# A change to a kernel

A Trainium2 kernel in Tile. Each change is traced through the code before it is run; then its result is given, and at the end why.

## The inputs

From the reference program:

~~~python
D_MODEL = 1024
BATCH = 1
SEQ = 256
DEPTH = 1
DEC_BATCH = 1
DEC_SEQ = 1024
PAST_LEN = 128
HEAD_DIM = 64
A_HEADS = 8
A_KV_HEADS = 2
A_WINDOW = 128
B_GROUPS = ((128, 1), (512, 4), (2048, 16))
B_HEADS_PER_GROUP = 4
B_HEADS = B_HEADS_PER_GROUP * len(B_GROUPS)
N_BIAS_HEADS = A_HEADS + B_HEADS
REL_BUCKETS = 32
REL_MAX_DISTANCE = 1024
D_FF = 4 * D_MODEL
A_Q = A_HEADS * HEAD_DIM
A_KV = A_KV_HEADS * HEAD_DIM
B_W = B_HEADS * HEAD_DIM
B_OUT = B_HEADS_PER_GROUP * HEAD_DIM
IN_COLS = A_Q + 2 * A_KV + 3 * B_W + 2 * D_MODEL
RMS_EPS = 1e-6
NEG_INF = -1e30
kernel_name = 'hybrid_gated_window_dilated_encoder'
_drawn_inputs = setup_inputs
def setup_inputs(seed: int = 0) -> dict:
    key = jax.random.key(seed)
    ks = jax.random.split(key, 14)
    def nrm(k, shape, scale):
        return scale * jax.random.normal(k, shape, jnp.float32)
    return {
        'x_prompt': nrm(ks[0], (BATCH, SEQ, D_MODEL), 1.0),
        'x_sample': nrm(ks[1], (DEC_BATCH, DEC_SEQ, D_MODEL), 1.0),
        'rel_bias': nrm(ks[2], (REL_BUCKETS, N_BIAS_HEADS), 0.5),
        'g_mix': 1.0 + nrm(ks[3], (DEPTH, D_MODEL), 0.05),
        'w_in': nrm(ks[4], (DEPTH, D_MODEL, IN_COLS), D_MODEL ** -0.5),
        'b_gate': nrm(ks[5], (DEPTH, 2 * D_MODEL), 0.1),
        'w_branch_a': nrm(ks[6], (DEPTH, A_Q, D_MODEL), A_Q ** -0.5),
        'w_branch_b': nrm(ks[7], (DEPTH, B_OUT, D_MODEL), B_OUT ** -0.5),
        'w_out': nrm(ks[8], (DEPTH, D_MODEL, D_MODEL), D_MODEL ** -0.5),
        'attn_sink': nrm(ks[9], (DEPTH, A_HEADS), 0.5),
        'g_mlp': 1.0 + nrm(ks[10], (DEPTH, D_MODEL), 0.05),
        'w_up': nrm(ks[11], (DEPTH, D_MODEL, D_FF), D_MODEL ** -0.5),
        'w_down': nrm(ks[12], (DEPTH, D_FF, D_MODEL), D_FF ** -0.5),
        'g_final': 1.0 + nrm(ks[13], (D_MODEL,), 0.05),
    }
def setup_inputs(seed=0):
    import zlib
    import numpy as np
    out = dict(_drawn_inputs(seed))
    spreads = {}
    factors = {'g_mix': 6.058, 'b_gate': 8.0, 'attn_sink': 8.0, 'g_mlp': 4.64}
    for name, (base, spread) in spreads.items():
        noise = np.random.default_rng([zlib.crc32(name.encode()), seed]).standard_normal(out[name].shape)
        drawn = base * np.exp(spread * noise) if base else spread * noise
        out[name] = __import__('jax').numpy.asarray(drawn.astype(out[name].dtype))
    for name, factor in factors.items():
        out[name] = (out[name] * factor).astype(out[name].dtype)
    return out
~~~

## The kernel

This version passes the check below. Parts that the changes do not touch are left out, as marked.

~~~python
from contextlib import ExitStack
import numpy as np
import concourse.bass as bass
import concourse.tile as tile
from concourse import mybir
from concourse._compat import with_exitstack
from concourse.masks import make_identity
F32 = mybir.dt.float32
F32R = mybir.dt.float32r
AF = mybir.ActivationFunctionType
ALU = mybir.AluOpType
P = 128
D = 1024
KC = D // P
# ... lines 15 to 27 left out
N_M, N_Q, N_W, N_Z = 33, 8, 10, 3
# ... lines 29 to 41 left out
def _constants():
# ... lines 43 to 45 left out
    for step, window, same, _, _, length, zero in LINES:
# ... lines 47 to 52 left out
        hots.append((np.arange(BUCKETS + 1)[:, None] == b).astype(np.float32))
    return np.concatenate(hots, axis=1)
def _bands(start, length):
    tiles = []
    for i in range(length // P - 1):
        a = start + P * i
        tiles.append(([(0, P, a + 64, a)], 2 * P, 0))
    e = start + length
    tiles.append(([(0, 64, start, start), (64, 64, e - 64, e - P)], P, 64))
    return tiles
# ... lines 63 to 77 left out
):
# ... lines 79 to 92 left out
    small = ctx.enter_context(tc.tile_pool(name="small", bufs=4))
    slots = ctx.enter_context(tc.tile_pool(name="slots", bufs=N_M))
    psum = ctx.enter_context(tc.tile_pool(name="psum", bufs=1, space=PSUM))
    narrow, narrows = ExitStack(), []
    def slot(name, shape=(P, D), dt=F32):
        return slots.tile(list(shape), dt, name=name, tag="m", bufs=N_M)
    def wslot(name, shape=(P, D), dt=F32):
        return slots.tile(list(shape), dt, name=name, tag="w", bufs=N_W)
    def qslot(name, shape, dt=F32):
        return narrows[0].tile(list(shape), dt, name=name, tag="q", bufs=N_Q)
    def bank(tag, name=None):
        return psum.tile([P, 512], F32, name=name or tag, tag=tag, bufs={"mm": 3, "sc": 2, "pt": 2, "pv": 1}[tag])
# ... lines 105 to 129 left out
        def at(self, k, t0, n, nk=1):
# ... lines 131 to 140 left out
    def mm3(ps, pairs):
        seq = [x for (lh, ll), (rh, rl) in pairs for x in ((ll, rh), (lh, rl), (lh, rh))]
        for i, (a, b) in enumerate(seq):
# ... lines 144 to 146 left out
    def run(gen):
        for _ in gen:
            pass
    specs, ready = [], []
    def spec_cols(src, c):
        specs.append((src[:, :, c : c + P], (P, KC, P), wslot))
    for c in PLAIN:
        spec_cols(w_in3, OFF_G + P * c)
    for c in range(0, KC, 4):
        specs.append((w_b3[:, :, P * c : P * c + 4 * P], (P, 2, 4 * P), wslot))
    for c in range(0, KC, 2):
        specs.append((w_a3[:, :, P * c : P * c + 2 * P], (P, 4, 2 * P), wslot))
    n_out = len(specs)
    for h in range(2):
        for i in range(4):
            specs.append((w_out3[:, 2 * i : 2 * i + 2, 512 * h : 512 * h + 512], (P, 2, 512), wslot))
    specs[n_out + 2] = specs[n_out + 2][:2] + (slot,)
    taken, raws = [0], []
    def fetch():
        src, shape, _ = specs[len(raws)]
        raws.append(wslot("raw", shape))
        nc.sync.dma_start(raws[-1], src)
    def prepare_steps():
        i = len(ready)
        while len(raws) <= i:
            fetch()
        _, shape, make = specs[i]
        hi, lo = make("whi", shape, F32R), make("wlo", shape, F32R)
        ready.append((hi, lo))
        nc.scalar.activation(hi, raws[i], AF.Copy)
        yield
        nc.vector.tensor_tensor(lo, raws[i], hi.bitcast(F32), op=ALU.subtract)
    def prepare():
        for _ in prepare_steps():
            pass
    def weight(ahead=None):
        i = taken[0]
        taken[0] += 1
        while len(ready) < min(len(specs), i + 1 + (AHEAD if ahead is None else ahead)):
            prepare()
        while len(raws) < min(len(PLAIN), len(ready) + 1):
            fetch()
        return ready[i]
    ident = const.tile([P, P], F32, name="ident")
    make_identity(nc, ident)
    eps = const.tile([P, 1], F32, name="eps")
    nc.vector.memset(eps, EPS)
    bg = const.tile([P, 2 * KC], F32, name="bg")
    nsink = const.tile([P, AH], F32, name="nsink")
    tab = const.tile([P, P], F32, name="tab")
    nc.gpsimd.memset(tab, 0.0)
    nm_a = const.tile([P, AH, NT], F32, name="nm_a")
    l_a = const.tile([P, AH, NT], F32, name="l_a")
    flip = [0]
    def copy(out, in_, scale=None):
        flip[0] ^= 1
        if flip[0]:
            nc.scalar.activation(out, in_, AF.Copy, scale=1.0 if scale is None else scale)
        elif scale is None:
            nc.vector.tensor_copy(out, in_)
        else:
            nc.vector.tensor_scalar(out, in_, scale, None, op0=ALU.mult)
    NH = AH + 3 * BH
    scr_b = [dram.tile([T, 2, ROW], F32, name=f"scr_b{g}_") for g in range(3)]
    scr_o = [dram.tile([P, AH * HD], F32, name=f"scr_o{t}") for t in range(NT)]
    scr_x = [dram.tile([P, D], F32, name=f"scr_x{t}") for t in range(NT)]
    scr_u = [dram.tile([P, 7, 4, TH], F32, name=f"scr_u{g}") for g in range(FF // P // 8)]
    lines = {}
    def toeplitz(i, cols, first, lo):
        a = lines[i][:, :, :]
        n, length, zero = LINES[i][4:]
        return bass.AP(a.tensor, a.offset + length * lo + zero + first, [[n * length - 1, P], [length, 2], [1, cols]])
    def line(i, make):
        h0, n, length, _ = LINES[i][3:]
        first = sum(x[5] for x in LINES[:i])
        hs = make("z")[:, :length]
        nc.gpsimd.memset(hs, 0.0)
        nc.gpsimd.dma_start(hs[: BUCKETS + 1, :], hot[:, first : first + length])
        yield
        yield
        ps = bank("pt", "line")
        nc.tensor.matmul(ps[:, :length], tab, hs, start=True, stop=True)
        ln = make("z")[:NH, :length]
        nc.vector.tensor_copy(ln, ps[:NH, :length])
        d = dram.tile([n, length], F32, name=f"line{i}")
        nc.gpsimd.dma_start(d, ln[h0 : h0 + n, :])
        wide = dram.tile([P, n, length], F32, name=f"wide{i}")
        nc.gpsimd.dma_start(wide, d[:, :].unsqueeze(0).to_broadcast([P, n, length]))
        lines[i] = wide
        yield
    act = [[None, None] for _ in range(7)]
    hp, xn = {}, {}
    def split_steps(hi, lo, src):
        nc.scalar.activation(hi, src, AF.Copy)
        yield
        nc.vector.tensor_tensor(lo, src, hi.bitcast(F32), op=ALU.subtract)
        yield
    def halves(which, raw):
        for i in range(2):
            act[which][i] = slot("chi", (P, 2, 512), F32R), slot("clo", (P, 2, 512), F32R)
            yield from split_steps(*act[which][i], raw[i])
    def steps_of(gen, n):
        for _ in range(n):
            next(gen, None)
    def left(which, k):
        hi, lo = act[which][k // 2]
        return hi[:, k % 2, :], lo[:, k % 2, :]
    def turned(t, tags=("pt", "pt")):
        banks = []
        for h in range(2):
            ps = bank(tags[h], "tr")
            for i in range(4):
                k = 4 * h + i
                nc.tensor.transpose(ps[:, P * i : P * (i + 1)], xn[t][:, P * k : P * (k + 1)], ident)
            banks.append(ps.rearrange("p (i q) -> p i q", i=4))
        del xn[t]
        return banks
    def six(ps, lefts, rights, first, last, mid=None):
        seq = [x for (lh, ll), (rh, rl) in zip(lefts, rights) for x in ((rl, lh), (rh, ll), (rh, lh))]
        for i, (a, b) in enumerate(seq):
            nc.tensor.matmul(ps, a, b, start=first and i == 0, stop=last and i == len(seq) - 1,
                             skip_group_check=True)
            if mid and i == len(seq) // 2 - 1:
                mid()
    def each(part, sub):
        hi, lo = part
        if sub is None:
            return [(hi[:, k, :], lo[:, k, :]) for k in range(KC)]
        if len(hi.shape) == 4:
            return [(hi[:, sub, k, :], lo[:, sub, k, :]) for k in range(4)]
        return [(hi[:, 4 * sub + k, :], lo[:, 4 * sub + k, :]) for k in range(4)]
    def seven(ps, which, right, sub, first=True, last=True, mid=None):
        six(ps, [left(which, k) for k in range(4)], each(right, sub), first, last, mid)
    def prompt(part, tag="pv", mid=None):
        ps = bank(tag)
        lefts = [(hp[k // 4][0][:, k % 4, :], hp[k // 4][1][:, k % 4, :]) for k in range(KC)]
        six(ps[:, :NP], lefts, each(part, None), True, True, mid)
        return ps
    def right_pair(cols, out, make=wslot, halt=False):
        eng = nc.vector if halt else nc.gpsimd
        raw = [make("raw", (P, KC, P)) for _ in range(2)]
        for i in range(2):
            nc.sync.dma_start(raw[i], cols[i])
        yield
        b11, b21, b12, b22 = raw[0][:, :4], raw[0][:, 4:], raw[1][:, :4], raw[1][:, 4:]
        ta, tb = make("ta", (P, 2, 4, P)), make("tb", (P, 2, 4, P))
        eng.tensor_tensor(tb[:, 0], b12, b11, op=ALU.subtract)
        eng.tensor_tensor(ta[:, 1], b22, b12, op=ALU.subtract)
        if halt:
# ... lines 296 to 299 left out
        for src, shape in ((raw[0], (P, KC, P)), (ta, (P, 2, 4, P)), (tb, (P, 2, 4, P)), (raw[1], (P, KC, P))):
            out.append((wslot("whi", shape, F32R), wslot("wlo", shape, F32R)))
# ... lines 302 to 313 left out
    def load_unit(u):
        st = {}
# ... lines 316 to 325 left out
        st["q"] = [Pair(slot("q", (P, NS), F32R), None) for _ in range(2)]
        for h in range(2):
            for a in range(2):
                nc.sync.dma_start(st["q"][h].s[HALVES[a], :].bitcast(F32), scr_qa[u][a, h, :, :NS])
        if u:
            load_prompt(u, st)
# ... lines 332 to 335 left out
        st["k"], st["v"] = shared["k"], shared["v"]
        return st
    def load_prompt(u, st):
        for h in range(2):
            st["q"][h].p = qslot("qp", (P, NP), F32R)
            for a in range(2):
                nc.sync.dma_start(st["q"][h].p[HALVES[a], :].bitcast(F32), scr_qa[u][a, h, :, NS:])
# ... lines 343 to 346 left out
        b = make("bias", (P, 2, 3 * P))
        nc.gpsimd.dma_start(b, toeplitz(0, 3 * P, -P, 2 * u))
        return b
    def load_bias_b(g, i, t, make):
        b = make("bias", (P, 2, 2 * P), n=2)
        if g == 2:
            nc.gpsimd.dma_start(b[:, :, :P], toeplitz(4, P, 0, 2 * i))
            nc.gpsimd.dma_start(b[:, :, P:], toeplitz(5, P, 0, 2 * i))
            return b, b[:, :, :P], b[:, :, P:]
        if t == 0:
            nc.gpsimd.dma_start(b, toeplitz(g + 1, 2 * P, -64, 2 * i))
            return b, None, None
        flat = b[:, :, :P]
        nc.gpsimd.dma_start(flat, toeplitz(3, P, 0, 2 * i))
        return None, flat, flat
    def values_rows(g, i, kt):
        c = (0, 256, 512 + P)[g] + P * i
        if kt >= 8:
            rows = scr_v[NS:, c : c + P]
            return rows[P * (kt - 8) : P * (kt - 7), :] if g == 0 else rows[kt - 8 :: 2, :]
        rows = scr_v[:NS, c : c + P]
        if g == 0:
            return rows[P * kt : P * kt + P, :]
        return rows[kt // 2 :: 4, :][P * (kt % 2) : P * (kt % 2) + P, :] if g == 1 else rows[kt::8, :]
    def batches():
        out = []
        for g in (2, 1, 0):
            for i in range(2):
                tiles = list(enumerate(_group_tiles(g)))
                while tiles:
                    n = 2 if len(tiles) > 1 and all(len(x[0]) == 1 and x[1] == P for _, x in tiles[:2]) else 1
                    out.append((g, i, tiles[:n]))
                    tiles = tiles[n:]
        return out
    BATCHES = batches()
    def attention_b(make):
        steps = [BATCHES[j : j + 2] for j in range(0, len(BATCHES), 2)]
        n = len(steps)
        held, rows, live, bias = {}, {}, {}, {}
        def load(j):
            if j >= n:
                return
            qk = held[j] = make("qk", (P, 2, 4 * P))
            for b, (g, i, tiles) in enumerate(steps[j]):
                o = 0
                for t, (pieces, W, _) in tiles:
                    for a, (p0, m, qa, ka) in enumerate(pieces):
                        nc.sync.dma_start(qk[:, b, o + p0 : o + p0 + m], scr_qb[g][i][:, qa : qa + m])
                        k = o + P + P * a
                        nc.sync.dma_start(qk[:, b, k : k + W], scr_kb[g][i][:, ka : ka + W])
                    o += 2 * P
                    if t == 0 or (g, t) == (1, 8):
                        bias[j, b] = load_bias_b(g, i, t, make)
        def load_v(j):
            if not 0 <= j < n:
                return
            v = rows[j] = make("v", (P, 2, 2, P))
            for b, (g, i, tiles) in enumerate(steps[j]):
                o = 0
                for t, (pieces, W, _) in tiles:
                    for _, _, _, ka in pieces:
                        for k in range(W // P):
                            nc.sync.dma_start(v[:, b, o, :], values_rows(g, i, ka // P + k))
                            o += 1
        def scores(j):
# ... lines 412 to 423 stand in the diff
                        ps, d = banks[h], HALVES[h]
                        for a, (p0, nq, _, _) in enumerate(pieces):
                            q, k = 2 * P * x + p0, 2 * P * x + P + P * a
# ... lines 427 to 444 stand in the diff
            for b, (_, _, tiles) in enumerate(steps[j]):
                ps = bank("pt")
                a = 2 * sum(W // P for _, (_, W, _) in tiles)
                for k in range(a):
                    nc.tensor.transpose(ps[:, P * k : P * k + P],
                                        s[:, b, k % 2, P * (k // 2) : P * (k // 2) + P], ident)
                out.append((ps, a))
# ... lines 452 to 460 stand in the diff
            for b, (g, i, tiles) in enumerate(steps[j]):
                for x, (t, (pieces, W, _)) in enumerate(tiles):
                    for h in range(2):
                        c = P * (2 * b + x) + HD * h
                        for k in range(W // P):
                            for a, r in enumerate(HALVES):
                                nc.tensor.matmul(pv[r, c : c + HD], pt[:, b, 2 * (x + k) + h, r],
                                                 v[:, b, x + a * (len(pieces) - 1) + k, HALVES[h]],
                                                 start=k == 0, stop=k == W // P - 1)
            return pv, st
        def leave(j, pv, st):
            o = make("o", (P, 4, ROW), n=2)
            for b, (g, i, tiles) in enumerate(steps[j]):
                c, nt = 2 * b, len(tiles)
                if b == 0 or nt != len(steps[j][0][2]) or nt == 1:
                    m = 4 if b == 0 and nt == len(steps[j][1][2]) == 2 else nt
                    copy(o[:, c : c + m, : 2 * HD], pv[:, P * c : P * (c + m)].rearrange("p (x c) -> p x c", c=P))
                    nc.gpsimd.tensor_copy(o[:, c : c + m, 2 * HD :], st[:, c : c + m, :])
                for x, (t, (pieces, _, _)) in enumerate(tiles):
                    for p0, nq, qa, _ in pieces:
                        nc.gpsimd.dma_start(scr_b[g][qa : qa + nq, i, :], o[p0 : p0 + nq, c + x, :])
        load(0)
        yield
        for j in range(n + 2):
# ... lines 485 to 503 stand in the diff
        yield
        yield
        unit0 = load_unit(0), load_bias(0, wslot)
        yield
        for i in range(2):
            h21[i] = slot("hhi", (P, 2, 512), F32R), slot("hlo", (P, 2, 512), F32R)
            for j in range(2):
                nc.sync.dma_start(h21[i][j].bitcast(F32), scr_h[i][:, j])
        prepare()
        yield
    unit0 = None
    first_part = ExitStack()
    first_part.enter_context(tc.manual_schedule(engines=ALL))
    h21 = [None, None]
    def home(t, k):
        return (act[A11], act[A12], h21, act[A22])[2 * (t // 4) + k // 4][k % 4 // 2]
    def h_at(k, t0, n):
        if t0 >= NS:
            (hi, lo), c, q = hp[k // 4], k % 4, slice(t0 - NS, t0 - NS + n)
        else:
            (hi, lo), c, q = home(t0 // P, k), k % 2, slice(t0 % 512, t0 % 512 + n)
        return hi[:, c, q], lo[:, c, q]
    with ExitStack() as pre:
        late = pre.enter_context(tc.tile_pool(name="values", bufs=1))
        def own(name, shape, dt=F32, n=1):
            return late.tile(list(shape), dt, name=name, tag=name, bufs=n)
        xs, sds = {}, {}
        gm = slot("gm")
        NV = (512, 384)
        v_raw, v_parts = {}, {}
        def load_x(t):
            xs[t] = slot("xt")
            nc.sync.dma_start(xs[t], x_rows(t))
        def load_v(v, i):
            raw = v_raw[v, i] = slot("vraw", (P, 2, NV[v]))
            ks = slice(2 * i, 2 * i + 2)
            if v == 0:
                nc.sync.dma_start(raw, w_in3[:, ks, OFF_V : OFF_V + 512])
            else:
                nc.sync.dma_start(raw[:, :, :P], w_in3[:, ks, 640 : 640 + P])
                nc.sync.dma_start(raw[:, :, P:], w_in3[:, ks, OFF_V + 512 : OFF_V + 768])
        def split_v(v, i):
            if v == 0:
                hi, lo = wslot("vhi", (P, 2, 512), F32R), wslot("vlo", (P, 2, 512), F32R)
            else:
                hi, lo = own("v2", (P, 2, 384), F32R, 8), own("v2", (P, 2, 384), F32R, 8)
            split(hi, lo, v_raw.pop((v, i)))
            v_parts[v, i] = hi, lo
        def square(t):
            xn[t] = slot("xn")
            ss = small.tile([P, 1], F32, name="ss")
            nc.scalar.activation(xn[t], xs[t], AF.Square, accum_out=ss)
            sds[t] = small.tile([P, 1], F32, name="sd")
            nc.scalar.activation(sds[t], ss, AF.Sqrt, bias=eps, scale=1.0 / D)
        def scale(t):
            rs = small.tile([P, 1], F32, name="rs")
            nc.vector.reciprocal(rs, sds.pop(t))
            nc.vector.scalar_tensor_tensor(xn[t], xs.pop(t), rs, gm, op0=ALU.mult, op1=ALU.mult)
        def two(name):
            return [slot(name, (P, 2, 512)) for _ in range(2)]
        def turn(t):
            if t in (0, 4):
                for x in (act[A11], act[A12]) if t == 0 else (h21, act[A22]):
                    for i in range(2):
                        x[i] = slot("hhi", (P, 2, 512), F32R), slot("hlo", (P, 2, 512), F32R)
# ... lines 569 to 571 left out
            banks = turned(t, ("pt", "sc"))
            yield
            jobs = []
            for h in range(2):
                if t >= 8:
                    cols = slice(P * (t - 8), P * (t - 7))
                    jobs.append((hp[h], cols, banks[h]))
                    continue
                cols = slice(P * (t % 4), P * (t % 4) + P)
                for i in range(2):
                    jobs.append((home(t, 4 * h + 2 * i), cols, banks[h][:, 2 * i : 2 * i + 2, :]))
            for (hi, _), cols, src in jobs:
                nc.scalar.activation(hi[:, :, cols], src, AF.Copy)
            for (hi, lo), cols, src in jobs:
# ... lines 586 to 593 left out
            for i in range(2):
                p0, p1 = (banks[h][:, 2 * i : 2 * i + 2, :] for h in range(2))
# ... lines 596 to 604 left out
        def values(t, v, ps, ks=range(KC)):
            n = NV[v]
            for k in ks:
                lh, ll = h_at(k, P * t, P)
                rh, rl = (x[:, k % 2, :] for x in v_parts[v, k // 2])
                for j, (a, b) in enumerate(((lh, rh), (lh, rl), (ll, rh))):
# ... lines 611 to 622 left out
        load_v(0, 0)
        load_v(0, 1)
        load_x(2)
        load_v(0, 2)
        load_v(0, 3)
# ... lines 628 to 632 left out
        load_v(1, 0)
        load_v(1, 1)
        load_x(6)
        load_x(7)
        load_v(1, 2)
        load_v(1, 3)
        load_x(8)
        load_x(9)
        warm = small.tile([P, 1], F32, name="sd")
# ... lines 642 to 658 left out
        pss = [bank("mm", "v") for _ in range(2)]
# ... lines 660 to 671 left out
        nc.vector.tensor_scalar(nsink, nsink, -1.0, None, op0=ALU.mult)
# ... lines 673 to 676 left out
        for t in range(2, NT):
# ... lines 678 to 690 left out
            ps = bank("mm", "v")
# ... lines 692 to 702 left out
        side = more()
# ... lines 704 to 706 left out
        for t in (4, 5, 6, 7, 8, 9, 0, 1, 2, 3):
            ps = bank("mm", "v")
            values(t, 1, ps)
            steps_of(side, 3)
            evac(t, 1, ps)
        run(side)
    if True:
        both = first_part.enter_context(tc.tile_pool(name="both", bufs=1))
        ticks, stores = [0], []
# ... lines 716 to 718 left out
        def store(dst, src):
            stores.append((ticks[0], dst, src))
        def flush(all_=False):
            while stores and (all_ or stores[0][0] < ticks[0]):
                nc.sync.dma_start(*stores.pop(0)[1:])
        class Rows:
# ... lines 725 to 733 left out
            def sum(self, t0, n, ps, other):
                out, a, b = self.views(t0, n, ps, other)
                nc.vector.scalar_tensor_tensor(out, a, self.scale, b, op0=ALU.mult, op1=ALU.add)
# ... lines 737 to 739 left out
        class Parts:
# ... lines 741 to 747 left out
            def sum(self, t0, n, ps, other):
                nc.vector.scalar_tensor_tensor(other, ps, self.scale, other, op0=ALU.mult, op1=ALU.add)
                split(*self.pieces(t0, n), other)
            def direct(self, t0, n, ps):
                hi, lo = self.pieces(t0, n)
                nc.scalar.activation(hi, ps[:, :n], AF.Copy, scale=self.scale)
                nc.vector.scalar_tensor_tensor(
                    lo, ps[:, :n], self.scale, hi.bitcast(F32), op0=ALU.mult, op1=ALU.subtract)
# ... lines 756 to 758 left out
                self.c = c
            def sum(self, t0, n, ps, other):
                z = stage("z")
                nc.vector.tensor_tensor(z, ps, other, op=ALU.add)
                store(scr_g[self.c][:, t0 : t0 + n], z)
            def direct(self, t0, n, ps):
                z = stage("z")[:, :n]
                nc.scalar.activation(z, ps[:, :n], AF.Copy)
                store(scr_g[self.c][:, t0 : t0 + n], z)
        def out_of(c):
            if c < 512:
                return Parts(scr_qa[c // P], 0.125)
            if c == 512:
                return Parts(scr_ka, 1.0)
            if c >= OFF_G:
                return Gate((c - OFF_G) // P)
            queries = c < OFF_K
            g, i = divmod((c - (OFF_Q if queries else OFF_K)) // P, 2)
            return Rows((scr_qb if queries else scr_kb)[g][i], g, 0.125 if queries else 1.0)
        def pair(b, parts, cols, nxt, hooks, beside):
            one, two = (out_of(c) for c in cols)
            x, y = bank("mm", "x"), bank("mm", "y")
            np_ = []
            nb = right_pair([w_in3[:, :, c : c + P] for c in nxt], np_, halt=True) if nxt else iter(())
            seven(x, A11, parts[0], 0, last=False, mid=beside)
            c1 = stage("c")
            nc.scalar.activation(c1, x, AF.Copy, scale=one.scale)
            steps_of(b, 2)
            beside()
            seven(y, A12, parts[0], 1, mid=beside)
            one.sum(0, 512, y, c1)
            steps_of(b, 2)
            beside()
            pa = prompt(parts[0], "mm", beside)
            next(nb, None)
            next(hooks, None)
            one.direct(NS, NP, pa)
            beside()
            seven(x, S2, parts[1], 0, False, False, beside)
            c2 = stage("c")
            nc.scalar.activation(c2, x, AF.Copy, scale=one.scale)
            steps_of(b, 2)
            beside()
            z = bank("mm", "z")
            seven(z, S3, parts[1], 1, last=False, mid=beside)
            c7 = stage("c")
            nc.scalar.activation(c7, z, AF.Copy, scale=two.scale)
            beside()
            next(hooks, None)
            def halfway():
                beside()
                steps_of(nb, 1)
            seven(x, S1, parts[2], 0, False, False, halfway)
            two.sum(512, 512, x, c7)
            steps_of(nb, 1)
            beside()
            next(hooks, None)
            seven(z, A22, parts[2], 1, False, mid=beside)
            one.sum(512, 512, z, c2)
            steps_of(nb, 2)
            beside()
            next(hooks, None)
            seven(x, S4, parts[3], 1, False, mid=beside)
            two.direct(0, 512, x)
            beside()
# ... lines 824 to 835 stand in the diff
        for j in range(len(PAIRS)):
            if j == len(PAIRS) - 1:
                hooks = entering()
            else:
                hooks = line((4, 5, 2, 3, 1, 0)[j], stage) if j < len(LINES) else iter(())
            b, p = pair(b, p, PAIRS[j], PAIRS[j + 1] if j + 1 < len(PAIRS) else None, hooks, tick)
        run(att_b)
        flush(True)
    first_part.close()
    narrows.append(narrow.enter_context(tc.tile_pool(name="narrows", bufs=N_Q)))
    merged = {}
    if True:
        att_pool = ExitStack()
        att = att_pool.enter_context(tc.tile_pool(name="att", bufs=3))
        def a3(name, shape=(P, 2, 3 * P), n=3, dt=F32):
            return att.tile(list(shape), dt, name=name, tag=name, bufs=n)
        tiles = []
        for t in range(NT):
            s0, m = (0, 8) if t < 8 else (8, 2)
            lo, hi = max(t - 1, s0), min(t + 1, s0 + m - 1)
            tiles.append((lo, P * (hi - lo + 1), P * (lo - t + 1)))
        live, units = {}, {}
        def scores(u, t):
            st, bias = units[u]
            lo, W, c0 = tiles[t]
            s = a3("s")
            m = small.tile([P, 2], F32, name="m", tag="m")
            nm, l = nm_a[:, 2 * u : 2 * u + 2, t], l_a[:, 2 * u : 2 * u + 2, t]
            for h in range(2):
                ps = bank("sc")
                q = st["q"][h][:, P * t : P * t + P]
                nc.tensor.matmul(ps[:, :W], q, st["k"][1][:, P * lo : P * lo + W], start=True, stop=False)
                nc.tensor.matmul(ps[:, :W], q, st["k"][0][:, P * lo : P * lo + W], start=False, stop=True)
                nc.vector.tensor_tensor_reduce(
                    s[:, h, :W], ps[:, :W], bias[:, h, c0 : c0 + W], 1.0, -3.0e38,
                    op0=ALU.add, op1=ALU.max, accum_out=m[:, h : h + 1],
                )
            nc.vector.scalar_tensor_tensor(nm, m, -1.0, nsink[:, 2 * u : 2 * u + 2], op0=ALU.mult, op1=ALU.min)
            for h in range(2):
                nc.scalar.activation(
                    s[:, h, :W], s[:, h, :W], AF.Exp, bias=nm[:, h : h + 1], accum_out=l[:, h : h + 1]
                )
            live[u, t] = s
        def transposes(u, t):
            W = tiles[t][1]
            s = live[u, t]
            pt = a3("pt", (P, 6, P), 2)
            jobs = [(b, h) for b in range(W // P) for h in range(2)]
            banks = []
            for i, (b, h) in enumerate(jobs):
                if i % 4 == 0:
                    banks.append((i, min(len(jobs), i + 4), bank("pt")))
                ps = banks[-1][2]
                nc.tensor.transpose(ps[:, P * (i % 4) : P * (i % 4) + P], s[:, h, P * b : P * b + P], ident)
            for i, e, ps in banks:
                copy(pt[:, i:e, :], ps[:, : P * (e - i)].rearrange("p (i q) -> p i q", q=P))
            live[u, t] = pt
        def values_of(u, t):
            lo, W, _ = tiles[t]
            pt = live.pop((u, t))
            v, rest = units[u][0]["v"]
            pv = bank("pv")
            for h in range(2):
                for b in range(W // P):
                    k = lo + b
                    src = v[:, k, HALVES[u // 2]] if k < 8 else rest[:, k - 8, HALVES[u // 2]]
                    for rows_ in HALVES:
                        nc.tensor.matmul(pv[rows_, HD * h : HD * h + HD], pt[:, 2 * b + h, rows_], src,
                                         start=b == 0, stop=b == W // P - 1)
            o = a3("o", (P, P), 4)
            copy(o, pv[:, :P])
# ... lines 907 to 913 left out
        def logits():
            for c in PLAIN:
                hi, lo = weight()
                for t0, n in BLOCKS[::2] + BLOCKS[1:2]:
                    ps = bank("mm")
# ... lines 919 to 940 left out
        def merge(i, t):
            r = rows_b.pop((i, t))
            nm, ls = r[:, :, :, 2 * HD : 2 * HD + 2], r[:, :, :, 2 * HD + 2 :]
            mm = small.tile([P, 2, 2], F32, name="mm_", tag="m")
            nc.vector.tensor_tensor(mm, nm[:, :, 0], nm[:, :, 1], op=ALU.min)
            nc.vector.tensor_tensor(mm, mm, nm[:, :, 2], op=ALU.min)
            e = small.tile([P, 2, 3, 2], F32, name="e", tag="e", bufs=2)
            nc.vector.tensor_tensor(e, mm.unsqueeze(2).to_broadcast([P, 2, 3, 2]), nm, op=ALU.subtract)
            nc.scalar.activation(e, e, AF.Exp)
            z = small.tile([P, 2, 3, 2], F32, name="z", tag="z", bufs=2)
            nc.vector.tensor_tensor(z, e, ls, op=ALU.mult)
# ... lines 952 to 954 left out
            nc.vector.tensor_tensor(e, e, z[:, :, 0].unsqueeze(2).to_broadcast([P, 2, 3, 2]), op=ALU.mult)
            yield
            for j in range(2):
                o = r[:, j, :, : 2 * HD].rearrange("p g (h d) -> p g h d", h=2)
                nc.vector.tensor_tensor(o, o, e[:, j].unsqueeze(3).to_broadcast([P, 3, 2, HD]), op=ALU.mult)
# ... lines 960 to 966 left out
        def merges_of(seq):
            load_rows(*seq[0])
            for n, x in enumerate(seq):
# ... lines 970 to 975 left out
    if True:
# ... lines 977 to 979 left out
        def turn_merged(t, tag="sc"):
# ... lines 981 to 983 left out
            ps = bank(tag)
# ... lines 985 to 987 left out
            parts = []
            for j in range(2):
                hi, lo = (x.at(j, P * t, P).rearrange("p (q m) -> p q m", m=k) for x in (ob_hi, ob_lo))
                parts.append((hi, lo, ps[:, P * j : P * j + P].rearrange("p (m q) -> p q m", m=k)))
            banks_t["b", t] = parts
            for hi, _, src in parts:
                nc.scalar.activation(hi, src, AF.Copy)
        def low_b(t):
            for hi, lo, src in banks_t.pop(("b", t)):
# ... lines 997 to 1001 left out
        def divide(t):
            o = rows_o[t]
            nc.vector.tensor_tensor(o, o, l_a[:, :, t].unsqueeze(2).to_broadcast([P, AH, HD]), op=ALU.mult)
        def turn_a(t):
# ... lines 1006 to 1008 left out
            o = rows_o.pop(t)
            ps = bank("pt")
# ... lines 1011 to 1015 left out
            parts = [(o_hi.at(k, P * t, P, per), o_lo.at(k, P * t, P, per), p3[:, k : k + per, :])
                     for k in range(0, 4, per)]
            banks_t["a", t] = parts
            for hi, _, src in parts:
                nc.scalar.activation(hi, src, AF.Copy)
        def low_a(t):
            for hi, lo, src in banks_t.pop(("a", t)):
# ... lines 1023 to 1070 left out
        run(merges)
# ... lines 1072 to 1074 left out
        jobs = [(x, b, c) for b in range(3) for x in "ba" for c in range(KC if x == "b" else 4)]
        jobs += [("a", b, c) for b in range(3) for c in range(4, KC)]
        sgs = {}
        def load_gate(i):
            if i < len(jobs):
                x, b, c = jobs[i]
# ... lines 1081 to 1086 left out
        def open_gate(i):
            if i < len(jobs):
                c = jobs[i][2] + KC * (jobs[i][0] == "b")
# ... lines 1090 to 1111 left out
        run(fill)
        load_gate(4)
        load_gate(5)
        side = {0: [(turn_a, 0)], 1: [(low_a, 0), (turn_a, 1)], 2: [(low_a, 1), (turn_merged, 4)],
# ... lines 1116 to 1122 left out
        for i, (x, b, c) in enumerate(jobs):
# ... lines 1124 to 1129 left out
            for f, t in side.get(i, ()):
# ... lines 1131 to 1141 left out
            ps = bank("mm")
            run(mm3(ps[:, :n], [((hi[:, k, cols], lo[:, k, cols]), tuple(y.at(k, t0, n) for y in src))
# ... lines 1144 to 1146 left out
            m, sg = mT.at(c, t0, n), sgs.pop(i)
            if x == "b":
                nc.vector.tensor_tensor(m, ps[:, :n], sg, op=ALU.mult)
            else:
                nc.vector.tensor_tensor(sg, ps[:, :n], sg, op=ALU.mult)
# ... lines 1152 to 1158 left out
    def turn_prompt(t, tags=("pt", "pt")):
# ... lines 1160 to 1163 left out
        banks = turned(t, tags)
        yield
        for h in range(2):
            nc.scalar.activation(hp_raw[h][:, :, cols], banks[h], AF.Copy)
    def split_prompt():
        for h in range(2):
            hp[h] = slot("phi", (P, 4, NP), F32R), slot("plo", (P, 4, NP), F32R)
            split(*hp[h], hp_raw.pop(h))
    def turn_sample(t):
# ... lines 1173 to 1176 left out
        banks = turned(t)
        yield
        for h in range(2):
            for i in range(2):
                nc.scalar.activation(raws_h[half, h][i][:, :, cols], banks[h][:, 2 * i : 2 * i + 2, :], AF.Copy)
# ... lines 1182 to 1199 left out
    def second_pair(out):
# ... lines 1201 to 1204 left out
        def parts(src):
            out.append((wslot("whi", src.shape, F32R), wslot("wlo", src.shape, F32R)))
            return split_steps(*out[-1], src)
        yield from parts(raw[0])
# ... lines 1209 to 1214 left out
        yield from parts(ta)
        nc.vector.tensor_tensor(tb[:, 1], b21, ta[:, 0], op=ALU.subtract)
        yield from parts(tb)
        yield from parts(raw[1])
    def right_up(j, out, make=wslot):
        return right_pair([w_up3[:, :, c : c + P] for c in (2 * P * j, 2 * P * j + P)], out, make)
    with ExitStack() as pre:
# ... lines 1222 to 1236 left out
        for hh in range(2):
            sl = slice(512 * hh, 512 * hh + 512)
            ws = [weight(0) for _ in range(4)]
            for t in range(NT):
                m = m_parts.pop(t)
                ps = bank("mm")
                run(mm3(ps, [(m[k], (ws[k // 2][0][:, k % 2, :], ws[k // 2][1][:, k % 2, :]))
# ... lines 1244 to 1256 left out
                turning = (turn_sample if t < 9 else turn_prompt)(t - 1) if t else iter(())
# ... lines 1258 to 1260 left out
                ss = small.tile([P, 1], F32, name="ss")
                nc.scalar.activation(xn[t], x2[t], AF.Square, accum_out=ss)
                sd = small.tile([P, 1], F32, name="sd")
# ... lines 1264 to 1267 left out
                rs = small.tile([P, 1], F32, name="rs")
                nc.vector.reciprocal(rs, sd)
                nc.vector.scalar_tensor_tensor(xn[t], x2[t], rs, gm, op0=ALU.mult, op1=ALU.mult)
# ... lines 1271 to 1275 left out
        run(sums)
        run(halves(S2, combined[S2]))
# ... lines 1278 to 1283 left out
    class Down:
        def __init__(self):
            self.blocks, self.sums, self.raw, self.rights, self.lefts = {}, {}, {}, {}, {}
            self.t, self.tags, self.late, self.banks, self.rs = {}, 0, None, {}, {}
# ... lines 1288 to 1302 left out
        def combine(self, n, g):
            at = lambda k, h: self.blocks[g, k, h]
            if n == 0:
                self.t[g] = [slot("t1", (P, 2, 512)) for _ in range(2)]
                jobs = self.t[g], at(0, 1), at(0, 0)
            elif n == 2:
                jobs = self.t[g], at(1, 1), self.t[g]
            elif n == 3:
                jobs = at(0, 1), at(1, 1), at(0, 1)
            elif n == 5:
                jobs = self.t[g], at(1, 0), self.t[g]
            else:
                return
            for o, a, b in zip(*jobs):
# ... lines 1317 to 1328 left out
        def fetch(self, n, g):
# ... lines 1330 to 1333 left out
            raw.append(slot("uraw", (P, 4, P)))
            nc.sync.dma_start(raw[2], scr_u[g][:, i, :, 512:])
        def left(self, n, g, k):
# ... lines 1337 to 1343 left out
            self.lefts.setdefault((n, g), []).append((hi, lo))
# ... lines 1345 to 1398 left out
        def bank(self, n, t, first):
            if first and n not in (2, 3):
                tag = ("mm", "pt", "sc", "mm", "pt", "sc", "mm", "pv")[self.tags % 8]
                self.tags += 1
                self.banks[t] = bank(tag, "dn")
            return self.banks[t]
        def square(self, c, t):
            junk, row = wslot("junk", (P, 512)), self.row(c, t)
            nc.scalar.activation(junk, self.total(c, t), AF.Square, accum_out=self.sq[:, row, c % 2 : c % 2 + 1])
            if c % 2:
                v = self.total(c, t)
                nc.gpsimd.tensor_tensor(v, v, self.gf[:, 512:], op=ALU.mult)
        def spread(self, c, t):
# ... lines 1412 to 1414 left out
            self.rs[row] = small.tile([P, 1], F32, name="sd")
            nc.scalar.activation(self.rs[row], sq[:, 0:1], AF.Sqrt, bias=eps, scale=1.0 / D)
        def scale(self, c, t):
            row = self.row(c, t)
            rs = small.tile([P, 1], F32, name="rs")
# ... lines 1420 to 1423 left out
            nc.vector.scalar_tensor_tensor(a, a, rs, self.gf[:, :512], op0=ALU.mult, op1=ALU.mult)
            nc.sync.dma_start(y_rows(row)[:, :512], a)
        def go(self):
            with tc.tile_pool(name="down", bufs=1) as self.late:
                for s, (n, g) in enumerate(JOBS):
                    if s == len(JOBS) - 14:
                        self.gf = wslot("gf")
                        nc.sync.dma_start(self.gf, g_final.partition_broadcast(P))
                        self.sq = small.tile([P, NT, 2], F32, name="sqs", tag="sqs", bufs=1)
                    final = TO[n][0] if n > 4 and g == NG - 1 else None
                    side = self.ahead(s)
                    for t in range(5):
                        ps = self.bank(n, t, g % 2 == 0)
                        six(ps, self.rights[n, g], [self.at(n, g, t, k) for k in range(4)],
                            g % 2 == 0 and n not in (2, 3), g % 2 == 1 and n not in (1, 2))
                        next(side, None)
# ... lines 1440 to 1456 left out
    with ExitStack() as pre:
        late = pre.enter_context(tc.tile_pool(name="stage", bufs=1))
        def stage(name, n, bufs=1):
# ... lines 1460 to 1463 left out
        def relu2_sum(out, ps, other):
            nc.vector.tensor_tensor(out, ps, other, op=ALU.add)
            nc.vector.scalar_tensor_tensor(out, out, 0.0, out, op0=ALU.max, op1=ALU.mult)
        opened = {}
        def first_two(j, parts):
            x, y = bank("mm", "x"), bank("pt", "y")
            seven(x, A11, parts[0], 0, last=False)
            c1 = stage("c7", 512)
            nc.scalar.activation(c1, x, AF.Copy)
            seven(y, A12, parts[0], 1)
            opened[j] = x, y, c1
        def up(j, b, parts, hooks):
            def prompt_out(ps, dst):
                for i, d in enumerate(dst):
# ... lines 1478 to 1481 left out
            if j == 1:
                x, y, c1 = opened.pop(j)
                z = bank("sc", "z")
            else:
                x, y, z = bank("mm", "x"), bank("pt" if j else "sc", "y"), bank("sc", "z")
                seven(x, A11, parts[0], 0, last=False)
# ... lines 1488 to 1491 left out
                seven(y, A12, parts[0], 1)
# ... lines 1493 to 1495 left out
            if j:
                pa = prompt(parts[0])
# ... lines 1498 to 1502 left out
            seven(x, S2, parts[1], 0, False, False)
# ... lines 1504 to 1511 left out
            seven(z, S3, parts[1], 1, last=False)
# ... lines 1513 to 1515 left out
            seven(x, S1, parts[2], 0, False, False)
# ... lines 1517 to 1522 left out
            seven(z, A22, parts[2], 1, False)
# ... lines 1524 to 1531 left out
            seven(x, S4, parts[3], 1, False)
            relu2(u12[:, :512], x)
            next(hooks, None)
            if not j:
                steps_of(nb, 1)
                prompt_out(prompt(parts[0]), (u11, u21))
                steps_of(nb, 2)
            prompt_out(prompt(parts[3], "pv" if j else "mm"), (u12, u22))
# ... lines 1540 to 1548 left out
        def entering():
            run(halves(S3, combined[S3]))
            yield
            run(turn_prompt(9))
            combine_last(0)
            yield
            run(halves(S1, combined[S1]))
            yield
            run(halves(A22, combined[A22]))
# ... lines 1558 to 1560 left out
            run(halves(S4, combined[S4]))
# ... lines 1562 to 1567 left out
        for j in range(last + 1):
            b = up(j, *b, entering() if not j else down.begin() if j == last else iter(()))
# ... lines 1570 to 1573 left out
def kernel(**inputs):
# ... lines 1575 to 1578 left out
    for name, a in [(n, inputs[n]) for n in _INS] + [("hot", _constants())]:
        a = np.ascontiguousarray(a)
        arrays[f"in_{name}_dram"] = a
        args.append(nc.dram_tensor(f"in_{name}_dram", a.shape, mybir.dt.from_np(a.dtype), kind="ExternalInput").ap())
    for i, (shape, dtype) in enumerate(_OUTS):
        dt = mybir.dt.from_np(np.dtype(dtype))
        args.append(nc.dram_tensor(f"out_{i}_dram", shape, dt, kind="ExternalOutput").ap())
# ... lines 1586 to 1589 left out
~~~

## The check

Each version is built for the chip and then run in the instruction-level simulator with its race detector on. The run must end, and the outputs must be finite and agree with the reference within bounds. A version can fail by a data race, a semaphore race, a deadlock, NaN or inf, wrong values, a read of memory that it has not written, or a refusal by the build. The simulator fills memory that was never written with NaN and refuses most reads of bytes that still belong to an earlier tile. Tile gives a tile its slot at its first write; tiles of one tag take their slots in the order in which the code first writes them, while other ready work may be reordered; a deadlock over slots is found when the kernel is built.

## Change 1, to the kernel above

~~~diff
--- before.py
+++ after.py
@@ -412,12 +412,12 @@
             qk = held.pop(j)
             s = make("s", (P, 2, 2, 2 * P))
             st = small.tile([P, 4, 4], F32, name="st", tag="st", bufs=4)
-            nc_ = []
+            parts = []
             banks = [bank("sc") for _ in range(2)]
             for b, (g, i, tiles) in enumerate(steps[j]):
                 whole, *flat = bias[max(x for x in bias if x <= (j, b))]
-                jobs = []
                 for x, (t, (pieces, W, c0)) in enumerate(tiles):
+                    jobs = []
                     bt = whole[:, :, c0 : c0 + W] if c0 is not None else flat[pieces[0][2] >= NS]
                     c = P * (2 * b + x)
                     for h in range(2):
@@ -427,18 +427,17 @@
                             nc.tensor.matmul(ps[p0 : p0 + nq, c : c + W], qk[d, b, q : q + nq],
                                              qk[d, b, k : k + W], start=True, stop=True)
                         jobs.append((s[:, b, h, P * x : P * x + W], ps[:, c : c + W], bt[:, h, :], 2 * b + x, h))
-                nc_.append((jobs, len(tiles)))
+                    parts.append(jobs)
             live[j] = s, st
-            return [exponentials(st, b, *x) for b, x in enumerate(nc_)]
-        def exponentials(st, b, jobs, nt):
-            m = small.tile([P, 2, 2], F32, name="m", tag="m")
+            return [(st, jobs) for jobs in parts]
+        def exponentials(st, jobs):
+            m = small.tile([P, 2], F32, name="m", tag="m")
             for d, src, bt, x, h in jobs:
                 nc.vector.tensor_tensor_reduce(d, src, bt, 1.0, -3.0e38, op0=ALU.add, op1=ALU.max,
-                                               accum_out=m[:, x - 2 * b, h : h + 1])
-            nc.vector.tensor_scalar(st[:, 2 * b : 2 * b + nt, :2], m[:, :nt, :], -1.0, None, op0=ALU.mult)
+                                               accum_out=m[:, h : h + 1])
+            nc.vector.tensor_scalar(st[:, x, :2], m, -1.0, None, op0=ALU.mult)
             for d, _, _, x, h in jobs:
                 nc.scalar.activation(d, d, AF.Exp, bias=st[:, x, h : h + 1], accum_out=st[:, x, 2 + h : 3 + h])
-            yield
         def transposes(j):
             s, st = live[j]
             out = []
@@ -452,9 +451,10 @@
             return out
         def turned_rows(j, banks):
             pt = make("pt", (P, 2, 4, P))
+            live[j] = pt, live[j][1]
             for b, (ps, a) in enumerate(banks):
                 copy(pt[:, b, :a, :], ps[:, : P * a].rearrange("p (i q) -> p i q", q=P))
-            live[j] = pt, live[j][1]
+                yield
         def values_of(j):
             (pt, st), v = live.pop(j), rows.pop(j)
             pv = bank("pv")
@@ -485,19 +485,18 @@
             banks = transposes(j - 1) if 0 <= j - 1 < n else None
             out = values_of(j - 2) if 0 <= j - 2 < n else None
             posts = scores(j) if j < n else []
-            if banks:
-                turned_rows(j - 1, banks)
-            for p in posts[:1]:
-                run(p)
-            yield
-            if out:
-                leave(j - 2, *out)
-            for p in posts[1:]:
-                run(p)
-            yield
-            load_v(j - 1)
-            load(j + 1)
-            yield
+            side = turned_rows(j - 1, banks) if banks else iter(())
+            for k in range(8):
+                if k < 4 and k < len(posts):
+                    exponentials(*posts[k])
+                if k == 1:
+                    if out:
+                        leave(j - 2, *out)
+                    load_v(j - 1)
+                    load(j + 1)
+                if k in (4, 5):
+                    next(side, None)
+                yield
     def entering():
         nonlocal unit0
         fetch()
@@ -824,12 +823,10 @@
             two.direct(NS, NP, prompt(parts[3], "mm", beside))
             beside()
             return nb, np_
-        turns_b = [18 * 2 + 1] + [18 * 2 + 7 + 8 * j + x for j in range(len(BATCHES) // 2 + 2) for x in range(3)]
         def tick():
             ticks[0] += 1
             flush()
-            if turns_b and ticks[0] >= turns_b[0]:
-                turns_b.pop(0)
+            if ticks[0] == 18 * 2 + 1 or ticks[0] > 18 * 2 + 5:
                 next(att_b, None)
         b, p = iter(()), parts0
         att_b = attention_b(stage)
~~~

### Trace

1. Hunks in order.
 - `scores`: `jobs` becomes per tile rather than per batch; `parts` gathers up to 2 × 2 = 4 lists. The two "sc" banks and `s` are the same.
 - `exponentials`: now a plain function for one tile; `m` shrinks to (P, 2), tag "m"; it writes `st[:, x, :2]` and `st[:, x, 2+h]`.
 - `turned_rows`: becomes a generator with a yield after each bank's copy; `live[j]` is set before the copies.
 - Main loop: one step is spread over 8 yields. `transposes`, `values_of` and `scores` run at k=0, exponentials at k=0..3, leave and loads at k=1, and the "pt" copies at k=4 and 5.
 - `tick`: advances `att_b` at tick 37 and at every tick from 42.

2. `exponentials`. Both entries of one `jobs` list carry the same `2 * b + x`, with h = 0 and 1. After the first loop the local `x` is that tile index, so `st[:, x, :2]` (P, 2) matches `m` (P, 2). The `tensor_tensor_reduce` has one PSUM input (`src`) and one SBUF input (`bt`), which is legal on VectorE. Both columns of `m` are written before `tensor_scalar` reads them. Closed.

3. Do all exponentials run before `transposes` reads `s`? A batch has at most 2 tiles and a step 2 batches, so there are at most 4 posts, run at k=0..3. The transposes of that step are at k=0 of the next. `if k < 4 and k < len(posts)` covers all of them.

4. Are both copies emitted before `values_of`? The first `next(side)` (k=4) creates `pt`, sets `live[j]` and copies b=0. The second (k=5) copies b=1. `values_of(j - 2)` runs at the next k=0. Between k=0 and k=4, `live[j-1]` still holds `s`, and nothing pops it. Closed in order.

5. "sc" banks: allocated at k=0, last read at k=3, next pair at the following k=0. `pair` uses only "mm" tags, since its `prompt` calls pass "mm". "pv": written at k=0 and evacuated in `leave` at k=1, where it formerly waited one call as well. Neither tag is requested in between by the printed code.

6. "pt" banks: `transposes(j - 1)` at k=0 takes `bank("pt")` once per batch, thus both of the `"pt": 2` buffers. They used to be copied out in the same call. Now they stay live across ticks k=0 to k=4 and 5. Question: does anything ask for "pt" in that interval? `line` does: `ps = bank("pt", "line")`, then a matmul, then `nc.vector.tensor_copy(ln, ps[:NH, :length])`. It runs as a hook inside `pair`, so its position has to be counted.

7. Ticks per pair, in code order: x A11 mid 1, after 2; y A12 mid 3, after 4; prompt mid 5, [hook 1], after 6; S2 mid 7, after 8; S3 mid 9, after 10, [hook 2]; S1 halfway 11, after 12, [hook 3]; A22 mid 13, after 14, [hook 4]; S4 mid 15, after 16; prompt mid 17, after 18. This agrees with the constant 18 in `18 * 2`. `line` yields twice before its bank, so hook 3 issues its matmul, after tick 18p + 12 and before 18p + 13.

8. Attention position: tick 37 does `load(0)`; tick 42 + 8j + k does step j, part k.
 - Pair 2: line after tick 48, j=0, k=6. No transposes have been issued yet, so it is free.
 - Pair 3: line after tick 66; 66 - 42 = 24, so j=3 and k=0 has just run.
 - At that point `transposes(2)` has written two "pt" banks, whose copies come at ticks 70 and 71.

9. Does pair 3 issue a line? `(4, 5, 2, 3, 1, 0)[3]` with `j < len(LINES)`: LINES has six entries, as the tuple and `toeplitz(5, ...)` indicate. `len(PAIRS)` is left out, but the removed schedule ran to about tick 36 + 7 + 8 × 25 + 2 = 245, over thirteen pairs, so pair 3 is not the last. Does step 2 exist with two batches? Group 2 alone has 8 sample and 2 prompt tiles per i, as `values_rows` and its kt ranges suggest; these are batched by two, 10 batches in all. Step 2 is batches 4 and 5: two banks of four transposes each. Both slots are occupied.

10. Following pair 3. The line matmul is a first write into a third "pt" tile, so it needs the release of one of the two `transposes(2)` banks. Each release depends on all the bank's accessors, including its copy, at tick 70 or 71.
 - PE: stopped at the line matmul; A22 and S4 of this pair are behind it.
 - VectorE: next is `tensor_copy(ln, ps...)`, which waits for that matmul. Everything later on VectorE is behind it, including the `tensor_tensor_reduce` of `exponentials(*posts[1])` at tick 67 and `one.sum(512, 512, z, c2)`.
 - ScalarE: at tick 67 its Exp needs that reduce. Its copy at tick 70 is behind that Exp.

11. Could `flip` rescue it? `copy` goes either to ScalarE or VectorE. If b=0 or b=1 goes to VectorE, it stands behind the `ln` copy. If it goes to ScalarE, it stands behind the Exp of tick 67, which needs VectorE. Both choices close the cycle: line matmul → slot release → copy → `ln` copy → line matmul.

12. Could reordering rescue it? The part is under `tc.manual_schedule(engines=ALL)`, named so as to keep each engine in the written order; the definition is not printed. The Trainium skill's "PSUM" page says ScalarE and VectorE queues are strict FIFO, and its matmuls start in program order, so an issued order is not escaped at run time.

13. Remaining places. Pair 4: line after tick 84, 42 = 5 × 8 + 2, so k=2 of j=5 again has both "pt" banks live. Pair 5: tick 102, 60 = 7 × 8 + 4: b=0 has been copied, so one slot is releasable. `lines` keys: `load(5)` at tick 75 needs `lines[2]`, set in pair 2; key 3 is first needed about tick 107, set in pair 3. No missing key. The `stage` buffer counts are left out.

14. Weighing. Values, operand shapes and initialisation hold. The one fault is the slot cycle on tag "pt" in pair 3, certain in written order, repeated in pair 4. The forecast is a deadlock over slots, expected to be found at build; the remaining doubt is the unprinted meaning of `manual_schedule`.

Verdict before the run: it deadlocks (chance of passing: 6 in 100).

### Result

The version deadlocked.

~~~text
DeadlockException: Deadlock detected!
Tile line_2146 (needed by I-2147, InstMatmult from kernel.py::228) is waiting for a slot of tag 'pt' of pool 'psum' (bufs=2); all of that tag's slots are held by pt_2101, pt_2106.
If the tiles on a line above must be live at the same time, raise bufs= for their tag or give some of them another tag.
  line 1583, in kernel: with tile.TileContext(nc) as tc:
~~~

## Trying a fix

Steps 6 to 10 found this: line_2146, needed by InstMatmult I-2147, is the bank of `line` in pair 3; pt_2101 and pt_2106 are the two banks of `transposes(2)`, which fill tag 'pt' (bufs=2). The line needs a bank outside 'pt'; "mm" has one to spare at hook 3.

~~~diff
--- before.py
+++ after.py
@@ -225,5 +225,5 @@
         yield
         yield
-        ps = bank("pt", "line")
+        ps = bank("mm", "line")
         nc.tensor.matmul(ps[:, :length], tab, hs, start=True, stop=True)
         ln = make("z")[:NH, :length]
~~~

At hook 3 only `x` and `z` hold "mm" banks; `y` and `pa` have been evacuated in earlier code. The line takes the third, and its `ln` copy frees it before the last `prompt` asks for one. PSUM size is unchanged. "sc" or "pv" would be live at k=0 of pair 3. The remaining risk is in unprinted code: the `stage` buffer counts, and loads that now come two ticks earlier than `PAIRS` may allow. Chance of passing: 86 in 100.

The patched version passed the check.

The pass confirms that the slot cycle is gone and that the left-out `stage` counts and `PAIRS` order allow the earlier loads; it does not prove that pair 3 is the one in the message, which names no pair. The patched version was not run on a chip. The patch cures the fault and keeps the whole change. It gives up the spare "mm" bank at hook 3: the last `prompt` now needs the release of the line's bank or of another one, such as `z`'s, and in the written order the copies that release these two come before it. The same line serves pair 4.

## Why change 1 failed

Tile gives a tile its slot at its first write, so a third "pt" tile needs one of the two earlier ones released, and each release waits for its copy. In the written order both copies stand behind the line's own. The kernel before the change was protected by `turned_rows(j - 1, banks)`, which copied both banks out in the call that filled them.

On a chip. The build stops while the instructions are being ordered, so no program exists and nothing reaches a chip.

The trace in hindsight. The forecast was right, by the true cause. Steps 6 to 8 decided it, and they hold. Step 9 inferred the tile counts and `len(PAIRS)`, whose own lines are left out, from printed code and the removed schedule. Step 12 guessed the effect of `manual_schedule`; the deadlock shows that no reordering escaped the cycle. The repeat in pair 4 (step 13) was never reached, and the patched version does not have it, since its line uses "mm".

To carry over. When an evacuation of PSUM banks is spread over later generator steps, list every other user of that tag and count the tick at which each one interleaves, against the tag's `bufs`. When a user is moved to another tag, check in the same way that one of the new tag's buffers is unused at that tick, or is released by work that does not wait for the moved tile.
